# Rescheduling the post-mix norm and residual update, the last transposes of H, and the second gate-weight split

A Trainium2 kernel in raw Bass, reviewed for correctness before it was run.

## The reference

~~~python
import jax
import jax.numpy as jnp
from jax import lax
import numpy as np
D_MODEL = 1024
BATCH = 1
SEQ = 512
DEPTH = 1
HEAD_DIM = 64
NSA_HEADS = 6
NSA_KV_HEADS = 2
NSA_GROUP = NSA_HEADS // NSA_KV_HEADS
CMP_BLOCK = 32
CMP_STRIDE = 16
CMP_HIDDEN = 256
SLC_BLOCK = 64
SLC_TOPN = 8
WIN = 512
NSA_QB = 64
FORCE_SCORE = 1e9
DIL_PAIRS = ((128, 1), (512, 4), (2048, 16))
DIL_HPG = 2
DIL_HEADS = DIL_HPG * len(DIL_PAIRS)
DIL_QB = 128
HG_HEADS = 4
HG_DIM = 64
HG_CHUNK = 64
LB_TINY = 1e-30
D_FF = 4 * D_MODEL
PLE_DIM = 256
EPS = 1e-6
NEG = -1e30
NSA_Q_W = NSA_HEADS * HEAD_DIM
NSA_KV_W = NSA_KV_HEADS * HEAD_DIM
DIL_W = DIL_HEADS * HEAD_DIM
HG_W = HG_HEADS * HG_DIM
IN_WIDTHS = (NSA_Q_W,) + (NSA_KV_W,) * 6 + (3 * NSA_HEADS,) + (DIL_W,) * 3 + (HG_W,) * 4
IN_TOTAL = sum(IN_WIDTHS)
MIX_W = NSA_Q_W + DIL_W + HG_W
kernel_name = 'hybrid_nsa_dilated_hgrn2_parallel'
def _rmsnorm(x, g):
    xf = x.astype(jnp.float32)
    y = xf * lax.rsqrt(jnp.mean(xf * xf, axis=-1, keepdims=True) + EPS)
    return (y * g.astype(jnp.float32)).astype(x.dtype)
def _softmax_masked(s, mask):
    s = jnp.where(mask, s, NEG)
    m = jnp.max(s, axis=-1, keepdims=True)
    e = jnp.where(mask, jnp.exp(s - m), 0.0)
    den = jnp.maximum(jnp.sum(e, axis=-1, keepdims=True), 1e-30)
    return e / den, (m + jnp.log(den))[..., 0]
def _alibi_slopes():
    n = NSA_HEADS + DIL_HEADS
    s = 2.0 ** (-8.0 * np.arange(1, n + 1) / n)
    quads = s.reshape(-1, 4)
    nsa = quads[:, 2:].reshape(-1)
    dil = quads[:, :2].reshape(-1)
    return jnp.asarray(nsa, jnp.float32), jnp.asarray(dil, jnp.float32)
def _compress(x, pos, w1, w2):
    B, Hk, S, Dh = x.shape
    n_cmp = (S - CMP_BLOCK) // CMP_STRIDE + 1
    idx = np.arange(n_cmp)[:, None] * CMP_STRIDE + np.arange(CMP_BLOCK)[None, :]
    blocks = jnp.take(x, jnp.asarray(idx.reshape(-1)), axis=2).reshape(B, Hk, n_cmp, CMP_BLOCK, Dh) + pos
    flat = blocks.reshape(B, Hk, n_cmp, CMP_BLOCK * Dh)
    return jax.nn.silu(flat @ w1) @ w2
def _nsa(q, kc, vc, ks, vs, kw, vw, gate_logits, cmp_pos, cmp_w1, cmp_w2, slopes):
    f32 = jnp.float32
    B, S, _ = q.shape
    dt = q.dtype
    qh = q.reshape(B, S, NSA_KV_HEADS, NSA_GROUP, HEAD_DIM).transpose(0, 2, 3, 1, 4) * (HEAD_DIM ** -0.5)
    def kvh(t):
        return t.reshape(B, S, NSA_KV_HEADS, HEAD_DIM).transpose(0, 2, 1, 3)
    gates = jax.nn.sigmoid(gate_logits.astype(f32)).reshape(B, S, NSA_KV_HEADS, NSA_GROUP, 3).transpose(0, 2, 3, 1, 4)
    k_cmp = _compress(kvh(kc), cmp_pos[0], cmp_w1[0], cmp_w2[0])
    v_cmp = _compress(kvh(vc), cmp_pos[1], cmp_w1[1], cmp_w2[1])
    n_cmp = k_cmp.shape[2]
    n_slc = S // SLC_BLOCK
    k_top = min(SLC_TOPN, n_slc)
    cmp_start = np.arange(n_cmp) * CMP_STRIDE
    cmp_end = jnp.asarray(cmp_start + CMP_BLOCK - 1)
    cmp_ctr = jnp.asarray(cmp_start + 0.5 * (CMP_BLOCK - 1), f32)
    slc_start = np.arange(n_slc) * SLC_BLOCK
    overlap = jnp.asarray(((cmp_start[:, None] < slc_start[None, :] + SLC_BLOCK)
                           & (cmp_start[:, None] + CMP_BLOCK > slc_start[None, :])).astype(np.float32))
    ks_blk = kvh(ks).reshape(B, NSA_KV_HEADS, n_slc, SLC_BLOCK, HEAD_DIM)
    vs_blk = kvh(vs).reshape(B, NSA_KV_HEADS, n_slc, SLC_BLOCK, HEAD_DIM)
    kw_pad = jnp.pad(kvh(kw), ((0, 0), (0, 0), (WIN, 0), (0, 0)))
    vw_pad = jnp.pad(kvh(vw), ((0, 0), (0, 0), (WIN, 0), (0, 0)))
    sl = slopes.reshape(1, NSA_KV_HEADS, NSA_GROUP, 1, 1)
    b_idx = jnp.arange(B)[:, None, None, None]
    h_idx = jnp.arange(NSA_KV_HEADS)[None, :, None, None]
    blk_ids = jnp.arange(n_slc)
    def block(i):
        q0 = i * NSA_QB
        t = q0 + jnp.arange(NSA_QB)
        tf = t.astype(f32)
        qi = lax.dynamic_slice_in_dim(qh, q0, NSA_QB, axis=3)
        gi = lax.dynamic_slice_in_dim(gates, q0, NSA_QB, axis=3)
        s_c = jnp.einsum('bkgqd,bknd->bkgqn', qi, k_cmp).astype(f32) - sl * jnp.abs(tf[:, None] - cmp_ctr[None, :])
        p_c, _ = _softmax_masked(s_c, cmp_end[None, :] <= t[:, None])
        o_c = jnp.einsum('bkgqn,bknd->bkgqd', p_c.astype(dt), v_cmp)
        imp = jnp.einsum('bkgqn,nm->bkqm', p_c, overlap)
        cur = (t // SLC_BLOCK)[:, None]
        forced = (blk_ids[None, :] == 0) | (blk_ids[None, :] == cur) | (blk_ids[None, :] == cur - 1)
        valid = blk_ids[None, :] <= cur
        score = jnp.where(valid, jnp.where(forced, FORCE_SCORE, imp), -FORCE_SCORE)
        top_s, top_i = lax.top_k(score, k_top)
        k_sel = ks_blk[b_idx, h_idx, top_i]
        v_sel = vs_blk[b_idx, h_idx, top_i]
        pos = top_i[..., None] * SLC_BLOCK + jnp.arange(SLC_BLOCK)
        m_s = (top_s >= 0)[..., None] & (pos <= t[:, None, None])
        dist = tf[:, None, None] - pos.astype(f32)
        s_s = jnp.einsum('bkgqd,bkqjld->bkgqjl', qi, k_sel).astype(f32) - sl[..., None] * dist[:, :, None]
        shp = s_s.shape
        p_s, _ = _softmax_masked(s_s.reshape(shp[0], shp[1], shp[2], shp[3], -1),
                                 m_s.reshape(shp[0], shp[1], 1, shp[3], -1))
        o_s = jnp.einsum('bkgqjl,bkqjld->bkgqd', p_s.reshape(shp).astype(dt), v_sel)
        kwi = lax.dynamic_slice_in_dim(kw_pad, q0, NSA_QB + WIN, axis=2)
        vwi = lax.dynamic_slice_in_dim(vw_pad, q0, NSA_QB + WIN, axis=2)
        kp = q0 - WIN + jnp.arange(NSA_QB + WIN)
        rel = t[:, None] - kp[None, :]
        m_w = (kp[None, :] >= 0) & (rel >= 0) & (rel < WIN)
        s_w = jnp.einsum('bkgqd,bknd->bkgqn', qi, kwi).astype(f32) - sl * rel.astype(f32)
        p_w, _ = _softmax_masked(s_w, m_w)
        o_w = jnp.einsum('bkgqn,bknd->bkgqd', p_w.astype(dt), vwi)
        o = gi[..., 0:1] * o_c + gi[..., 1:2] * o_s + gi[..., 2:3] * o_w
        return o.astype(dt)
    out = lax.map(block, jnp.arange(S // NSA_QB))
    return out.transpose(1, 0, 4, 2, 3, 5).reshape(B, S, NSA_Q_W)
def _dilated(q, k, v, slopes):
    f32 = jnp.float32
    B, S, _ = q.shape
    dt = q.dtype
    def heads(t):
        return t.reshape(B, S, DIL_HEADS, HEAD_DIM).transpose(0, 2, 1, 3)
    qh = heads(q) * (HEAD_DIM ** -0.5)
    kh = heads(k)
    vh = heads(v)
    groups = []
    for g, (w, d) in enumerate(DIL_PAIRS):
        hs = slice(g * DIL_HPG, (g + 1) * DIL_HPG)
        groups.append((qh[:, hs], kh[:, hs], vh[:, hs], slopes[hs], w, d))
    def block(i):
        q0 = i * DIL_QB
        t = q0 + jnp.arange(DIL_QB)
        outs, lses = [], []
        for qg, kg, vg, sg, w, d in groups:
            n_keys = w // d + 1
            dist = jnp.arange(n_keys) * d
            pos = t[:, None] - dist[None, :]
            idx = jnp.maximum(pos, 0).reshape(-1)
            qi = lax.dynamic_slice_in_dim(qg, q0, DIL_QB, axis=2)
            ki = jnp.take(kg, idx, axis=2).reshape(B, DIL_HPG, DIL_QB, n_keys, HEAD_DIM)
            vi = jnp.take(vg, idx, axis=2).reshape(B, DIL_HPG, DIL_QB, n_keys, HEAD_DIM)
            s = jnp.einsum('bhqd,bhqjd->bhqj', qi, ki).astype(f32) - sg[None, :, None, None] * dist.astype(f32)
            p, lse = _softmax_masked(s, pos >= 0)
            outs.append(jnp.einsum('bhqj,bhqjd->bhqd', p.astype(dt), vi))
            lses.append(lse)
        alpha = jax.nn.softmax(jnp.stack(lses), axis=0)
        return jnp.concatenate([outs[g] * alpha[g][..., None].astype(dt) for g in range(len(outs))], axis=1)
    out = lax.map(block, jnp.arange(S // DIL_QB))
    return out.transpose(1, 0, 3, 2, 4).reshape(B, S, DIL_W)
def _hgrn2(q, f_logit, inp, g, lb):
    f32 = jnp.float32
    B, S, _ = q.shape
    dt = q.dtype
    def heads(t):
        return t.astype(f32).reshape(B, S, HG_HEADS, HG_DIM).transpose(0, 2, 1, 3)
    qh, flh, vh = heads(q), heads(f_logit), heads(inp)
    lbh = lb.astype(f32).reshape(1, HG_HEADS, 1, HG_DIM)
    log_f = jnp.logaddexp(jnp.log(lbh + LB_TINY), jnp.log1p(-lbh) + jax.nn.log_sigmoid(flh))
    kh = -jnp.expm1(log_f)
    nc = S // HG_CHUNK
    def chunks(t):
        return t.reshape(B, HG_HEADS, nc, HG_CHUNK, HG_DIM).transpose(2, 0, 1, 3, 4)
    ar = jnp.arange(HG_CHUNK)
    causal = (ar[:, None] >= ar[None, :])[:, :, None]
    def step(state, xs):
        qc, kc, vc, lfc = xs
        b = jnp.cumsum(lfc, axis=2)
        diff = jnp.where(causal, b[:, :, :, None, :] - b[:, :, None, :, :], 0.0)
        decay = jnp.where(causal, jnp.exp(diff), 0.0)
        a = jnp.einsum('bhtd,bhsd,bhtsd->bhts', qc, kc, decay)
        o = jnp.einsum('bhts,bhse->bhte', a, vc) + jnp.einsum('bhtd,bhde->bhte', qc * jnp.exp(b), state)
        b_last = b[:, :, -1:, :]
        new_state = jnp.exp(b_last[:, :, 0, :])[..., None] * state + jnp.einsum('bhsd,bhse->bhde', kc * jnp.exp(b_last - b), vc)
        return new_state, o
    s0 = jnp.zeros((B, HG_HEADS, HG_DIM, HG_DIM), f32)
    _, o = lax.scan(step, s0, (chunks(qh), chunks(kh), chunks(vh), chunks(log_f)))
    o = o.transpose(1, 2, 0, 3, 4).reshape(B, HG_HEADS, S, HG_DIM)
    o = o * lax.rsqrt(jnp.mean(o * o, axis=-1, keepdims=True) + EPS)
    o = o.transpose(0, 2, 1, 3).reshape(B, S, HG_W) * jax.nn.silu(g.astype(f32))
    return o.astype(dt)
def setup_inputs(seed: int = 0) -> dict:
    key = jax.random.key(seed)
    ks = jax.random.split(key, 18)
    f32 = jnp.float32
    def nrm(k, shape, fan_in):
        return jax.random.normal(k, shape, f32) * (fan_in ** -0.5)
    def gain(k, shape):
        return 1.0 + 0.05 * jax.random.normal(k, shape, f32)
    return {
        'x': jax.random.normal(ks[0], (BATCH, SEQ, D_MODEL), f32),
        'p': jax.random.normal(ks[1], (DEPTH, BATCH, SEQ, PLE_DIM), f32),
        'w_in': nrm(ks[2], (DEPTH, D_MODEL, IN_TOTAL), D_MODEL),
        'w_out': nrm(ks[3], (DEPTH, MIX_W, D_MODEL), MIX_W),
        'cmp_pos': 0.02 * jax.random.normal(ks[4], (DEPTH, 2, CMP_BLOCK, HEAD_DIM), f32),
        'cmp_w1': nrm(ks[5], (DEPTH, 2, CMP_BLOCK * HEAD_DIM, CMP_HIDDEN), CMP_BLOCK * HEAD_DIM),
        'cmp_w2': nrm(ks[6], (DEPTH, 2, CMP_HIDDEN, HEAD_DIM), CMP_HIDDEN),
        'hg_lb': 0.1 * jax.random.normal(ks[7], (DEPTH, HG_W), f32),
        'g_pre_mix': gain(ks[8], (DEPTH, D_MODEL)),
        'g_post_mix': gain(ks[9], (DEPTH, D_MODEL)),
        'g_pre_mlp': gain(ks[10], (DEPTH, D_MODEL)),
        'g_post_mlp': gain(ks[11], (DEPTH, D_MODEL)),
        'w_up': nrm(ks[12], (DEPTH, D_MODEL, D_FF), D_MODEL),
        'w_down': nrm(ks[13], (DEPTH, D_FF, D_MODEL), D_FF),
        'g_ple': gain(ks[14], (DEPTH, D_MODEL)),
        'w_ple_gate': nrm(ks[15], (DEPTH, D_MODEL, D_MODEL), D_MODEL),
        'w_ple_proj': nrm(ks[16], (DEPTH, PLE_DIM, D_MODEL), PLE_DIM),
    }
def reference(x, p, w_in, w_out, cmp_pos, cmp_w1, cmp_w2, hg_lb, g_pre_mix, g_post_mix,
              g_pre_mlp, g_post_mlp, w_up, w_down, g_ple, w_ple_gate, w_ple_proj):
    nsa_slopes, dil_slopes = _alibi_slopes()
    sm = jax.nn.softmax(hg_lb.astype(jnp.float32), axis=0)
    lower_bounds = jnp.maximum(jnp.cumsum(sm, axis=0) - sm[0:1], 0.0)
    split_pts = [int(v) for v in np.cumsum(IN_WIDTHS)[:-1]]
    h = x
    for l in range(DEPTH):
        hn = _rmsnorm(h, g_pre_mix[l])
        proj = hn @ w_in[l]
        (nq, nkc, nvc, nks, nvs, nkw, nvw, ngate, dq, dk, dv, hq, hf, hi, hg) = jnp.split(proj, split_pts, axis=-1)
        o_nsa = _nsa(nq, nkc, nvc, nks, nvs, nkw, nvw, ngate, cmp_pos[l], cmp_w1[l], cmp_w2[l], nsa_slopes)
        o_dil = _dilated(dq, dk, dv, dil_slopes)
        o_hg = _hgrn2(hq, hf, hi, hg, lower_bounds[l])
        mix = jnp.concatenate([o_nsa, o_dil, o_hg], axis=-1) @ w_out[l]
        h = h + _rmsnorm(mix, g_post_mix[l])
        hn = _rmsnorm(h, g_pre_mlp[l])
        u = jnp.square(jax.nn.relu(hn @ w_up[l]))
        h = h + _rmsnorm(u @ w_down[l], g_post_mlp[l])
        gate = jax.nn.sigmoid(_rmsnorm(h, g_ple[l]) @ w_ple_gate[l])
        h = h + (p[l] @ w_ple_proj[l]) * gate
    return h
_drawn_inputs = setup_inputs
def setup_inputs(seed=0):
    import zlib
    import numpy as np
    out = dict(_drawn_inputs(seed))
    spreads = {}
    factors = {'cmp_pos': 6.727, 'g_ple': 23.925}
    for name, (base, spread) in spreads.items():
        noise = np.random.default_rng([zlib.crc32(name.encode()), seed]).standard_normal(out[name].shape)
        drawn = base * np.exp(spread * noise) if base else spread * noise
        out[name] = jnp.asarray(drawn.astype(out[name].dtype))
    for name, factor in factors.items():
        out[name] = (out[name] * factor).astype(out[name].dtype)
    return out
~~~

## The kernel before

This version passed the check below.

Parts that the change does not touch are left out, as marked.

~~~python
import concourse.bass as bass
from concourse import mybir
from contextlib import ExitStack
import numpy as np
P = 128
SEQ, DM, DFF, PLE = 512, 1024, 4096, 256
TT = SEQ // P
KT = DM // P
HD = 64
NH, NKV, NG = 6, 2, 3
CB, CS, NC, NCP = 32, 16, 31, 32
DIL = 4
MIX_ORDER = (0, 1, 2, 6, 7, 3, 4, 5)
PAN = 2048
EPS = 1e-6
NEG = -1e30
X_SPLIT = -40.0
LOG_TINY = float(np.log(1e-30))
N_IN = 18
G_PT = N_IN - 1
G_PLE = G_PT + 1
G_OUT = G_PLE + 1
G_MLP = G_OUT + 4
EIGHTHS, PAIRED = 8, 3
SKIP = 8 * PAIRED + 2
D_GATE = G_MLP + 4 * EIGHTHS
G_GATE = D_GATE - SKIP
N_PANELS = D_GATE + 4
C_NQ, C_KC, C_KS, C_VS, C_KW, C_VW, C_GT = 0, 384, 640, 768, 896, 1024, 1152
C_DQ, C_DK, C_DV, C_HQ, C_HF, C_HI, C_HG = 1170, 1554, 1938, 2322, 2578, 2834, 3090
# ... lines 31 to 33 left out
TB_NSA = TB_D12 + 2 * 2 * D12W
TB_CMP = TB_NSA + NH * SEQ
TB_RST = TB_CMP + NKV * TT * NG * NCP
TB_W = TB_RST + SEQ
SRD = 3
LEVELS = (2, 4, 8, 16, 32, 64)
HGC = 64
# ... lines 41 to 76 left out
def build(nc, xn, xt, wst, gpre, gvec, gpost, pos, w2, ctab, lmask, eye, out):
    fp32, f32r, i32 = mybir.dt.float32, mybir.dt.float32r, mybir.dt.int32
    ALU, ACT, AX = mybir.AluOpType, mybir.ActivationFunctionType, mybir.AxisListType
    ctx = ExitStack()
    with ctx:
        def sb(name, shape, dt):
            return ctx.enter_context(nc.sbuf_tensor(name, shape, dt))
        def sem(name):
            return ctx.enter_context(nc.semaphore(name))
# ... lines 86 to 92 left out
        AW = 27304
        arena = sb("arena", [P, AW], fp32)
        PB = [ctx.enter_context(nc.psum_tensor(f"bank{i}", [P, 512], fp32)) for i in range(8)]
# ... lines 96 to 105 left out
        T = view(aT, 11 * SEQ).rearrange("p (j t) -> p j t", t=SEQ)
        Q0, KS, KW, DQ0, DK0 = 0, 3, 4, 5, 8
        V = view(take(5 * SEQ), 5 * SEQ).rearrange("p (v j e) -> p v j e", v=5, e=P)
        VS, VW, DV0 = 0, 1, 2
        HG = view(take(1024), 1024).rearrange("p (j t) -> p j t", j=2)
# ... lines 111 to 116 left out
        HQ = view(aX, 1024).rearrange("p (j t) -> p j t", j=2)
        HF = view(aX + 1024, 1024).rearrange("p (j t) -> p j t", j=2)
        HI = view(aX + 2048, 1024).rearrange("p (i c) -> p i c", i=TT)
        tA, tB, tC, tD = (view(aX + 3072 + 1024 * n, 1024) for n in range(4))
        AD = view(aX + 7168, 1024).rearrange("p (h n t) -> p h n t", h=2, t=HGC)
        KKT = tC.rearrange("p (i c) -> p i c", i=TT)
        ST = tD.rearrange("p (j e c) -> p j e c", j=2, c=8)
        DX = HF
        SQ, RS = tA.rearrange("p (j t) -> p j t", j=2), tC.rearrange("p (j t) -> p j t", j=2)
        PT = view(aX, 8192).rearrange("p (a k j t) -> p a k j t", a=2, k=NKV, j=TT)
        SR = view(aX + 8192, SRD * NKV * SEQ).rearrange("p (a n) -> p a n", a=SRD * NKV)
        PCT = HG.rearrange("p j t -> p (j t)").rearrange("p (k t) -> p k t", k=NKV)
        VN = HG.rearrange("p j t -> p (j t)").rearrange("p (t v e) -> p t v e", t=TT, v=2)
        DPT = view(aX, 4096).rearrange("p (h i n) -> p h i n", h=2, i=TT)
        XT = view(aX, 4096).rearrange("p (k t) -> p k t", t=SEQ)
        XN = view(aT, 4096).rearrange("p (i n) -> p i n", i=TT)
# ... lines 133 to 136 left out
        KCV = view(aC, 1024).rearrange("p (b t) -> p b t", b=2)
        KD = view(aC + 1024, 1024).rearrange("p (b a u) -> p b a u", b=2, a=2)
        CT = view(aC, 1984).rearrange("p (b m k n) -> p b m k n", b=2, m=16, k=NKV)
        CA = view(aC + 2048, 1024).rearrange("p (b k u) -> p b k u", b=2, k=NKV)
        GS = view(aC, 1024)
        CHN = view(aC + 1536, 512).rearrange("p (b j) -> p b j", b=2)
        CHS = view(aC + 2048, 512)
        PC = view(aC + 2048, 768)
        CHa = aC + 2816
        CH = view(CHa, 248).rearrange("p (b j n) -> p b j n", b=2, j=2)
# ... lines 147 to 149 left out
        PR = view(TB_NSA, 4096).rearrange("p (i n) -> p i n", i=TT)
        assert TB_NSA + 4096 <= TB_W
        at[0] = TB_W
        H = view(take(4096), 4096).rearrange("p (i n) -> p i n", i=TT)
        Y = view(take(4096), 4096).rearrange("p (i n) -> p i n", i=TT)
        EX = view(take(3072), 3072).rearrange("p (m j n) -> p m j n", m=3, j=2)
        aU = take(4096)
        aR = take(3 * PAN)
        U = view(aU, 4096).rearrange("p (k t) -> p k t", t=SEQ)
        TMP = view(0, 1024).rearrange("p (k t) -> p k t", k=4)
        ACC = {1: Y[:, 0:2, 0:512], 3: Y[:, 0:2, 512:1024], 2: Y[:, 2:4, 0:512], 6: Y[:, 2:4, 512:1024],
               4: EX[:, 0], 5: EX[:, 1], 7: EX[:, 2]}
        SLOT = [raw[:, 0, :], raw[:, 1, :]] + [view(aR + PAN * n, PAN) for n in range(3)]
# ... lines 163 to 165 left out
        LATE_AT = (2, 3, 4, 0)
        YG = view(aR, 4096).rearrange("p (i n) -> p i n", i=TT)
# ... lines 168 to 174 left out
        ident = ident_s[:, :]
        ss_a, bias_a, rs_y, rs_h, ss_h = (st[:, o:o + 8] for o in (0, 8, 16, 24, 48))
        eps, warm = st[:, 56:57], st[:, 57:58]
        rs_sq = st[:, 32:36]
# ... lines 179 to 183 left out
        R = tab[:, TB_RST:TB_RST + SEQ]
# ... lines 185 to 267 left out
        chT_mm = sem("chT_mm")
        chT_ev = sem("chT_ev")
        c2_mm = sem("c2_mm")
        c2_ev = sem("c2_ev")
        cs_mm = sem("cs_mm")
        cs_add = sem("cs_add")
        cs_ev = sem("cs_ev")
        cs_exp = sem("cs_exp")
        cs_p = sem("cs_p")
        ct_mm = sem("ct_mm")
        ct_ev = sem("ct_ev")
        s_mm = sem("s_mm")
        s_ev = sem("s_ev")
        p_exp = sem("p_exp")
        p_done = sem("p_done")
        t_mm = sem("t_mm")
        t_ev = sem("t_ev")
        pv_done = sem("pv_done")
        dpv_done = sem("dpv_done")
        y_mm = sem("y_mm")
        y_ev = sem("y_ev")
        eps_set = sem("eps_set")
        y_sq = sem("y_sq")
        y_first = sem("y_first")
        y_gain = sem("y_gain")
        y_rms = sem("y_rms")
        h_done = sem("h_done")
        h_sq = sem("h_sq")
        h_rms = sem("h_rms")
        h_rs = sem("h_rs")
        h_turned = sem("h_turned")
        x_hi = sem("x_hi")
        x_lo = sem("x_lo")
        gx_hi = sem("gx_hi")
        gx_lo = sem("gx_lo")
        up_hi = sem("up_hi")
        up_lo = sem("up_lo")
        dn_mm = sem("dn_mm")
        dn_ev = sem("dn_ev")
        z_done = sem("z_done")
        gt_mm = sem("gt_mm")
        gt_sig = sem("gt_sig")
        o_done = sem("o_done")
        jobs = []
        def t_job(g, c, dst, scale=1.0):
            jobs.append((g, "T", c, P, None, dst, scale))
        def b_job(g, w, t, parts):
            jobs.append((g, "B", 0, w, t, parts, 1.0))
        def h_job(g, b):
            jobs.append((g, "H", 0, b, None, CHN[0:2 * NC, b, :], 1.0))
        def q_job(g, c, j):
            t_job(g, c, T[:, Q0 + j, :], -HD ** -0.5)
        for j in range(2):
            t_job(0, j * P, HF[:, j, :])
        for j in range(2):
# ... lines 323 to 339 left out
        BANK = (0, 1, 2, 3, 0, 1, 2, 3, 0, 1, 2, 3, 1, 2, 3, 0, 1, 2, 3, 1, 0, 2)
# ... lines 341 to 348 left out
        SPREAD = panel_jobs[14] + panel_jobs[15] + panel_jobs[16] + panel_jobs[17]
        H_JOB = [n for n, j in enumerate(jobs) if j[1] == "H"]
        H_PANELS = range(6, 14)
        NARROW = (*H_PANELS, G_PT)
# ... lines 353 to 366 left out
        LEVEL_AT = {g: g - 2 for g in range(2, 9)}
        STATE = 7
        steps = [("scale0",), ("split", 1), ("norm0",), ("split", 2)]
        for g in range(14):
# ... lines 371 to 393 left out
            if g == 0:
                steps.append(("decay",))
            if g in LEVEL_AT and LEVEL_AT[g] + 2 <= 6:
                steps.append(("level", LEVEL_AT[g] + 2))
            if g == 5:
# ... lines 399 to 402 left out
        PAIRS = (3,)
        def last_use(g):
# ... lines 405 to 408 left out
            if g < G_OUT:
                return y_mm, 8
            if g < G_MLP:
                c = g - G_OUT
                return (half_done, 2 + c // 2) if c % 2 == 0 else (y_mm, 8 + 2 * c + 2)
            if g < G_GATE:
                c = g - G_MLP
# ... lines 416 to 422 left out
        QUAD = ((0, 0), (1, 1), (0, 1), (1, 0))
        units = [(g, b, i) for g in range(NG) for b in range(2) for i in (3, 0, 2, 1)]
        NU, N_ROWS = len(units), NKV * len(units)
        NA = NU + TT
        TRB, OB, FB = (4, 5), 6, 7
        V_AT = {u: u for u in range(8)}
        T_FROM = 8
        C_SCORES, C_TURN = 3, 11
        SPLIT_AT = {0: 15, 5: 16, 9: 17, 16: G_PLE}
        PRODUCTS = ((3, 0), (3, 1), (0, 0), (0, 1), (1, 0), (1, 1), (2, 0), (2, 1))
        PRODUCTS_BY = [min(8, max(0, u - 19) + max(0, u - 23)) for u in range(NA + 2)]
# ... lines 434 to 437 left out
        V_JOBS, T_JOBS = panel_jobs[14] + panel_jobs[15], panel_jobs[16] + panel_jobs[17]
# ... lines 439 to 449 left out
        QB = PB[4:] + PB[:4]
        DOB = (0, 1, 2)
        ENDS = [(n % TT, slice(n // TT * 512, (n // TT + 1) * 512), QB[n][:, :]) for n in range(7)]
        ENDS += [(3, slice(512 + 256 * a, 768 + 256 * a), QB[(7, 0)[a]][:, 0:256]) for a in range(2)]
        ORDER = (3, 6, 2, 1, 5, 4, 7)
        SUMS = (6, 2, 1, 5, 7)
# ... lines 456 to 461 left out
        USE = {key: n for n, key in enumerate(uses)}
        M_AT = {(q, i): 7 * q + n for q in range(PAIRED) for n, i in enumerate(ORDER)}
        SLOTS = [dict(P=0, Q=2, R=3, S=1, T=4)]
        for q in range(PAIRED):
            a = SLOTS[q]
            SLOTS.append(dict(P=a["T"], Q=a["S"], R=a["Q"], S=a["R"], T=a["P"]))
        assert SLOTS[PAIRED]["S"] == G_MLP % 2 and SLOTS[PAIRED]["T"] == (G_MLP + 1) % 2
        HOME = {"u0": "S", "u1": "T", "u2": "S", "u3": "T", "b12": "R", "b22": "Q", "b11": "S", "b21": "T"}
        PANEL = {"u0": 0, "u1": 1, "u2": 4, "u3": 5, "b11": 2, "b12": 3, "b21": 6, "b22": 7}
# ... lines 471 to 496 left out
        M_LEFT = {3: quarter_u(0, 0), 6: TMP, 2: quarter_u(1, 0), 1: TMP, 5: quarter_u(0, 0), 7: quarter_u(0, 1),
# ... lines 498 to 500 left out
        LAST = tuple((nh, t) for nh in range(2) for t in range(TT))
# ... lines 502 to 505 left out
        GATE_X = ((0, 0), (1, 0), (0, 1), (2, 0), (1, 1), (3, 0), (2, 1), (3, 1))
# ... lines 507 to 616 left out
        def _(act):
# ... lines 618 to 650 left out
            for step in steps:
# ... lines 652 to 758 left out
                elif step[0] == "nsa":
# ... lines 760 to 774 left out
                    def product_copy(n):
                        t, nh = PRODUCTS[n]
                        act.wait_ge(y_mm, n + 1)
                        nc.scalar.activation(PR[:, t, nh * 512:(nh + 1) * 512], PB[FB][:, :], ACT.Copy).then_inc(y_ev, 1)
                    for u in range(NA + 2):
# ... lines 780 to 820 left out
                        for grp, part in pieces(u):
                            if grp % 2 and part == TT - 1:
                                act.wait_ge(pv_done, grp + 1)
                                nc.scalar.activation(Uhi[:, grp // 2, :], PB[OB][:, :], ACT.Copy).then_inc(mix_hi, 1)
# ... lines 825 to 832 left out
            def rms_y(k):
                nc.scalar.activation(rs_y[:, k:k + 1], rs_y[:, k:k + 1], ACT.Sqrt, scale=1.0 / DM,
                                     bias=bias_a[:, k:k + 1]).then_inc(y_rms, 1)
            def turned():
# ... lines 837 to 843 left out
            def rms_h(a):
                act.wait_ge(eps_set, 1)
                for t in range(TT):
                    k = TT * a + t
                    act.wait_ge(h_done, k + 1)
                    junk = (squares0, squares)[a][:, 2:4, :].rearrange("p a n -> p (a n)")
                    nc.scalar.activation(junk, H[:, t, :], ACT.Square,
                                         accum_out=ss_h[:, k:k + 1]).then_inc(h_sq, 1)
                    act.wait_ge(h_sq, k + 1)
                    nc.scalar.activation(rs_h[:, k:k + 1], ss_h[:, k:k + 1], ACT.Sqrt, scale=1.0 / DM,
                                         bias=eps).then_inc(h_rms, 1)
            def gate_hi(c):
                g = G_GATE + c
                act.wait_ge(raw_in[g % 2], 16 * (g // 2 + 1))
# ... lines 858 to 865 left out
            for t in range(TT):
                act.wait_ge(y_mm, 8 + t + 1)
                nc.scalar.activation(squares0[:, t % 2, :], QB[t][:, :], ACT.Square,
                                     accum_out=ss_a[:, t:t + 1]).then_inc(y_sq, 1)
                act.wait_ge(y_sq, t + 1)
            use_high(0, "u0")
            for t in range(TT):
                act.wait_ge(y_mm, 12 + t + 1)
                nc.scalar.activation(squares0[:, t % 2, :], QB[4 + t][:, :], ACT.Square,
                                     accum_out=rs_y[:, t:t + 1]).then_inc(y_sq, 1)
                act.wait_ge(y_sq, 4 + t + 1)
                act.wait_ge(y_first, 1)
                rms_y(t)
# ... lines 879 to 938 left out
            act.wait_ge(m_mm, M_AT[p, 5] + 1)
            late_high(0, LATE_AT[0])
            square(q, 2)
            use_high(p, 7)
            square(q, 3)
            act.wait_ge(m_mm, M_AT[p, 4] + 1)
            hi(G_MLP, 16 * (G_MLP // 2 + 1))
            late_high(1, LATE_AT[1])
            late_high(2, LATE_AT[2])
            act.wait_ge(m_mm, M_AT[p, 7] + 1)
            late_high(3, LATE_AT[3])
            hi(G_MLP + 1, 16 * ((G_MLP + 1) // 2 + 1))
            for g in range(G_MLP + 2, G_MLP + 4):
                hi(g)
            for f in range(4):
                v = 8 * q + 4 + f
                act.wait_ge(f_mm, v + 1)
                nc.scalar.activation(U[:, 4 + f, :], QB[4 + f][:, :], ACT.Relu).then_inc(f_relu, 1)
                act.wait_ge(f_relu, v + 1)
                nc.scalar.activation(U[:, 4 + f, :], U[:, 4 + f, :], ACT.Square).then_inc(f_sq, 1)
                late_high(4 + f, f)
                if f % 2:
                    hi(G_MLP + 4 + f // 2)
            gate_hi(0)
            act.wait_ge(h_rs, 1)
            for n, (nh, t) in enumerate(LAST):
                k, acc = TT + t, (ss_a, rs_y)[nh]
                if n == 3:
                    gate_hi(1)
                if n in (6, 7):
                    gate_x_high(n - 6, 0)
                act.wait_ge(dn_ev, 1 + 8 + n + 1)
                nc.scalar.activation(squares[:, n % 2, :], Y[:, t, nh * 512:(nh + 1) * 512], ACT.Square,
                                     scale=rs_sq[:, t:t + 1], accum_out=acc[:, k:k + 1]).then_inc(y_sq, 1)
                act.wait_ge(y_sq, 8 + n + 1)
                if nh:
                    act.wait_ge(y_first, 1 + t + 1)
                    rms_y(k)
            gate_x_high(0, 1)
            gate_x_high(2, 0)
            gate_x_high(1, 1)
            gate_x_high(3, 0)
            gate_x_high(2, 1)
            gate_x_high(3, 1)
            rms_h(1)
            for c in range(2, 4):
                gate_hi(c)
            act.wait_ge(h_rs, 2)
            for n, (t, c, bank) in enumerate(ENDS):
                act.wait_ge(gt_mm, n + 1)
                if n >= 4:
                    act.wait_ge(o_done, n - 3)
                nc.scalar.activation(Gsig[:, n % 4, 0:c.stop - c.start], bank, ACT.Sigmoid,
                                     scale=rs_h[:, TT + t:TT + t + 1]).then_inc(gt_sig, 1)
        @block.vector
        def _(dve):
            seq = [0]
            def link(ins):
                seq[0] += 1
                ins.then_inc(dve_seq, 1)
                dve.wait_ge(dve_seq, seq[0])
            def lo(g, count=None):
                dve.wait_ge(hi_done, g + 1 if count is None else count)
                nc.vector.tensor_tensor(Wlo[:, wsl(g), :], raw[:, g % 2, :], Whi[:, wsl(g), :].bitcast(fp32),
                                        ALU.subtract).then_inc(lo_done, 1)
            V2 = nc.vector
            def use_low(q, name):
                n = USE[q, name]
                dve.wait_ge(use_hi, n + 1)
                V2.tensor_tensor(Wlo[:, (n + 1) % 2, :], use_ready(q, name)[1], Whi[:, (n + 1) % 2, :].bitcast(fp32),
# ... lines 1009 to 1021 left out
            def left_sum(q, i):
                n = 5 * q + SUMS.index(i)
                dve.wait_ge(f_sq, 8 * q + (4 if i == 6 else 8))
                if n:
                    dve.wait_ge(usum, n)
                if i == 6 and q:
                    dve.wait_ge(op_lo, 2 * M_AT[q - 1, 1] + 2)
                elif i in (1, 5):
# ... lines 1030 to 1050 left out
            def level_args(lev):
# ... lines 1052 to 1054 left out
                L = LEVELS[lev - 1]
# ... lines 1056 to 1061 left out
            def level_products(lev):
# ... lines 1063 to 1065 left out
                L = LEVELS[lev - 1]
# ... lines 1067 to 1070 left out
            def scale_rows(n, bank):
# ... lines 1072 to 1077 left out
                for i in range(TT):
                    c = slice(i * P, (i + 1) * P)
                    ins = V2.scalar_tensor_tensor(out=dst[:, c].rearrange("p (r u) -> p u r", u=32),
                                                  in0=bank[:, c].rearrange("p (u r) -> p u r", r=DIL), scalar=scale,
# ... lines 1082 to 1084 left out
            for step in steps:
# ... lines 1086 to 1186 left out
                elif step[0] == "cmp_im2col":
                    dve.wait_ge(cmp_in, 8 * 16)
                    last = None
                    for b in range(2):
                        for k in range(NKV):
                            for mh in range(2):
                                src = CA[:, b, k, :].rearrange("p (n m) -> p m n", m=8)[:, :, mh:mh + NC]
                                bias = pos_s[:, b, 8 * mh:8 * mh + 8].unsqueeze(2).broadcast_to([P, 8, NC])
                                ins = V2.tensor_tensor(CT[:, b, 8 * mh:8 * mh + 8, k, :], src, bias, ALU.add)
                                if b == 1 and k == 1 and mh == 1:
                                    ins.then_inc(ct_done, 1)
                elif step[0] == "hidden_gate":
# ... lines 1199 to 1205 left out
                elif step[0] == "nsa":
# ... lines 1207 to 1285 left out
                    for u in range(NA + 2):
# ... lines 1287 to 1326 left out
                        for grp, part in pieces(u):
                            if grp in (1, 3) and part == TT - 1:
                                mix_lo_part(grp // 2, 2 + grp // 2 + 1)
                    dve.wait_ge(mix_hi, 6)
# ... lines 1331 to 1341 left out
                for k in range(KT):
                    dve.wait_ge(x_hi, k + 1)
                    V2.scalar_tensor_tensor(out=Xlo[:, k, :], in0=QB[k][:, :], scalar=gvec_s[:, 0, k:k + 1],
                                            in1=Xhi[:, k, :].bitcast(fp32), op0=ALU.mult,
                                            op1=ALU.subtract).then_inc(x_lo, 1)
            def gate_x_low(t, half):
                dve.wait_ge(gx_hi, GATE_X.index((t, half)) + 1)
                V2.tensor_tensor(gate_x(Wlo, t, half), QB[4 * half + t][:, :], gate_x(Whi, t, half).bitcast(fp32),
                                 ALU.subtract).then_inc(gx_lo, 1)
            def gate_lo(c):
                g = G_GATE + c
                dve.wait_ge(hi_done, g + 1)
                for k in range(4):
                    ins = V2.scalar_tensor_tensor(out=Xlo[:, 4 * (c % 2) + k, :], in0=raw[:, g % 2, k * 512:(k + 1) * 512],
                                                  scalar=gate_scale(c, k),
                                                  in1=Xhi[:, 4 * (c % 2) + k, :].bitcast(fp32), op0=ALU.mult,
                                                  op1=ALU.subtract)
                ins.then_inc(lo_done, 1)
            for g in range(G_OUT + 2, G_OUT + 4):
                lo(g)
            dve.wait_ge(res_in, 32)
            for t in range(TT):
                dve.wait_ge(y_sq, t + 1)
                V2.tensor_tensor(Y[:, t, 0:512], QB[t][:, :], gain0[:, 0:512], ALU.mult).then_inc(y_gain, 1)
            V2.tensor_scalar(bias_a[:, 0:TT], ss_a[:, 0:TT], 1.0 / DM, EPS, ALU.mult, ALU.add).then_inc(y_first, 1)
            use_low(0, "u0")
            for t in range(TT):
                dve.wait_ge(y_sq, 4 + t + 1)
                V2.tensor_tensor(Y[:, t, 512:1024], QB[4 + t][:, :], gain0[:, 512:1024], ALU.mult).then_inc(y_gain, 1)
                dve.wait_ge(y_rms, t + 1)
                link(V2.reciprocal(rs_y[:, t:t + 1], rs_y[:, t:t + 1]))
                dve.wait_ge(y_gain, 4 + t + 1)
                V2.scalar_tensor_tensor(out=H[:, t, :], in0=Y[:, t, :], scalar=rs_y[:, t:t + 1], in1=H[:, t, :],
                                        op0=ALU.mult, op1=ALU.add).then_inc(h_done, 1)
            turned()
            use_low(0, "u1")
            dve.wait_ge(h_rms, TT)
            link(V2.reciprocal(rs_h[:, 0:TT], rs_h[:, 0:TT]))
            V2.tensor_tensor(rs_sq, rs_h[:, 0:TT], rs_h[:, 0:TT], ALU.mult).then_inc(h_rs, 1)
            for q in range(PAIRED):
                p = q - 1
                if q:
                    accumulate(p, 1)
                    use_low(p, 5)
                    left_low(p, 4, 1)
                    left_low(p, 7, 0)
                    weight_sum(p, "S", "T", "S", ALU.subtract, ("b21",), 4)
                    use_low(q, "u1")
                    weight_sum(p, "T", "T", "Q", ALU.add, (), 5)
                    accumulate(p, 5)
                    use_low(p, 4)
                    left_low(p, 7, 1)
                use_low(q, "u2")
                if q:
                    accumulate(p, 4)
                    use_low(p, 7)
                else:
                    use_low(q, "u3")
                left_low(q, 3, 0)
                left_low(q, 3, 1)
                left_sum(q, 6)
# ... lines 1403 to 1477 left out
            def finish(t):
                k = TT + t
                dve.wait_ge(y_rms, k + 1)
                link(V2.reciprocal(rs_y[:, k:k + 1], rs_y[:, k:k + 1]))
                link(V2.tensor_tensor(rs_y[:, k:k + 1], rs_y[:, k:k + 1], rs_sq[:, t:t + 1], ALU.mult))
                dve.wait_ge(y_gain, 8 + LAST.index((1, t)) + 1)
                V2.scalar_tensor_tensor(out=H[:, t, :], in0=YG[:, t, :], scalar=rs_y[:, k:k + 1], in1=H[:, t, :],
                                        op0=ALU.mult, op1=ALU.add).then_inc(h_done, 1)
            for n, (nh, t) in enumerate(LAST):
                k, base = TT + t, 8
# ... lines 1488 to 1493 left out
                if nh:
                    dve.wait_ge(y_sq, 8 + LAST.index((0, t)) + 1)
                    V2.tensor_scalar(bias_a[:, k:k + 1], ss_a[:, k:k + 1], 1.0 / DM, EPS, ALU.mult,
                                     ALU.add).then_inc(y_first, 1)
# ... lines 1498 to 1525 left out
        def _(pe):
# ... lines 1527 to 1540 left out
            def w_out_part(c, ts):
# ... lines 1542 to 1546 left out
                for t in ts:
                    for k in order:
                        if c == 0 and k == 2:
                            pe.wait_ge(mix_lo, 5)
                        if c == 0 and t == 2 and k == order[0]:
                            pe.wait_ge(mix_lo, 5)
                        last = three(QB[4 * nh + t][:, :], M(MIX_ORDER[4 * kh + k], slice(t * P, (t + 1) * P)),
                                     W(g, k * 512, (k + 1) * 512), kh == 0 and k == order[0], kh == 1 and k == 3)
                    if kh == 1:
                        last.then_inc(y_mm, 1)
                if kh == 0 and (c or 0 in ts):
                    last.then_inc(half_done, 1)
            for step in steps:
# ... lines 1560 to 1693 left out
                elif step[0] == "nsa":
                    def scores(u):
# ... lines 1696 to 1703 left out
                        for k in range(NKV):
                            r = slice(k * HD, (k + 1) * HD)
                            mm(PB[2 * (u % 2) + k][:, 0:(i + 1) * P], T[r, Q0 + g, i * P:(i + 1) * P],
                               T[r, (KS, KW)[b], 0:(i + 1) * P], start=True, stop=True).then_inc(s_mm, 1)
                    def dil_scores(u):
                        i = u - NU
                        q, a = slice(i * P, (i + 1) * P), P if i == 0 else 0
                        pe.wait_ge(s_ev, NKV * (u - 1))
                        if i == 0:
                            pe.wait_ge(*evac_of(last_plain(len(jobs))))
                            pe.wait_ge(*evac_of(last_scaled(len(jobs))))
                        halves = [(hh, slice(hh * HD, (hh + 1) * HD), PB[2 * (u % 2) + hh]) for hh in range(2)]
                        for hh, p, bank in halves:
                            mm(bank[:, a:256], T[p, DQ0, q],
                               T[p, DK0, i * P + a - P:(i + 1) * P], start=True, stop=True)
                        for g in range(1, 3):
                            for r in range(DIL):
                                for hh, p, bank in halves:
                                    last = mm(bank[32 * r:32 * r + 32, 128 + g * P:256 + g * P],
                                              T[p, DQ0 + g, i * P + r:(i + 1) * P:DIL], T[p, DK0 + g, r:SEQ:DIL],
                                              start=True, stop=True)
                                    if g == 2 and r == DIL - 1:
                                        last.then_inc(s_mm, 1)
                    def product(n):
# ... lines 1728 to 1730 left out
                        for k in range(2):
                            last = three(PB[FB][:, :], W(G_PT, 1024 + k * SEQ + t * P, 1024 + k * SEQ + (t + 1) * P),
                                         W(G_PLE, k * DM + c, k * DM + c + 512), k == 0, k == 1)
                        last.then_inc(y_mm, 1)
                    def near_values(i):
                        pe.wait_ge(t_ev, NKV * (NU + i + 1))
                        pe.wait_ge(s_ev, NKV * (NA - 1))
                        for blk in (1, 0)[:i + 1]:
                            for hh in range(2):
                                c = slice(hh * HD, (hh + 1) * HD)
                                mm(PB[DOB[0]][c, i * P:(i + 1) * P], V[:, DV0, i + blk - 1, c],
                                   DPT[:, hh, i, blk * P:(blk + 1) * P], start=(blk == 1), stop=(blk == 0 or i == 0))
                    def far_values():
                        pe.wait_ge(v_in, 256)
                        for g in range(1, 3):
                            for r in range(DIL):
                                for hh in range(2):
                                    c = slice(hh * HD, (hh + 1) * HD)
                                    o = 128 + g * P + 32 * r
                                    last = mm(PB[DOB[g]][c, r * P:(r + 1) * P], V[:, DV0 + g, r, c],
                                              DPT[:, hh, :, o:o + 32], start=True, stop=True)
                        last.then_inc(dpv_done, 1)
                    def spread(u):
                        if u == 0:
                            pe.wait_ge(rs_done, 1)
                        for n, k in fill_of[u]:
# ... lines 1757 to 1761 left out
                            if kind == "T":
                                c += k * (P if g in NARROW else 256)
                                last = three(PB[FB][:, :], W(g, c, c + P), X(k, slice(0, SEQ)), k == 0, k == KT - 1)
                            else:
                                last = three(PB[FB][:, 0:256], X(k, slice(t * P, (t + 1) * P)),
                                             W(g, k * 256, (k + 1) * 256), k == 0, k == KT - 1)
                            if k == KT - 1:
# ... lines 1769 to 1782 left out
                    def cmp_scores():
                        pe.wait_ge(c2_ev, 4)
                        pe.wait_ge(s_ev, NKV * C_SCORES)
                        for i in range(TT):
                            for g in range(NG):
                                o = (i * NG + g) * NCP
                                for k in range(NKV):
                                    r = slice(k * HD, (k + 1) * HD)
                                    last = mm(PB[k][:, o:o + NCP], T[r, Q0 + g, i * P:(i + 1) * P], kcT[r, :],
                                              start=True, stop=True)
                                    if i == TT - 1 and g == NG - 1:
                                        last.then_inc(cs_mm, 1)
                    def turn_cmp():
# ... lines 1796 to 1818 left out
                    def values(grp, s):
# ... lines 1820 to 1824 left out
                        for k in range(NKV):
                            last = mm(PB[OB][k * HD:(k + 1) * HD, s * P:SEQ], V[:, (VS, VW)[b], s, k * HD:(k + 1) * HD],
                                      PT[:, grp % 2, k, s, s * P:SEQ], start=(b == 0 and s == 0), stop=False)
                        if b == 1 and s == TT - 1:
                            for k in range(NKV):
                                last = mm(PB[OB][k * HD:(k + 1) * HD, :], vcR[32 * g:32 * g + NCP, k, :],
# ... lines 1831 to 1840 left out
                                cmp_mlp()
                        elif u < NA:
                            dil_scores(u)
                        for n in products_at(u)[0:1]:
                            product(n)
                        if u == C_TURN:
                            turn_cmp()
                        if u == NA + 1:
                            near_values(0)
                            near_values(1)
                            pe.wait_ge(y_ev, 8)
                            w_out_part(0, (3, 2))
                        if u >= 2:
                            transposes(u - 2)
                        for n in products_at(u)[1:]:
                            product(n)
                        for grp, part in pieces(u):
                            values(grp, part)
                    near_values(2)
                    near_values(3)
                    far_values()
                    w_out_part(0, (0, 1))
            w_out_part(1, range(TT))
            w_out_part(2, range(TT))
            w_out_part(3, range(TT))
            def turn_h():
                for t in range(TT):
                    pe.wait_ge(h_done, t + 1)
                    for k, u in [(k, t) for k in range(4 + t)] + [(4 + t, u) for u in range(t + 1)]:
                        last = nc.tensor.transpose(QB[k][:, u * P:(u + 1) * P], H[:, u, k * P:(k + 1) * P], ident)
                        if t == TT - 1 and u == TT - 1:
                            last.then_inc(h_turned, 1)
            def turn_gate(t):
                pe.wait_ge(h_done, TT + t + 1)
                for half in range(2):
                    for k in range(4):
                        last = nc.tensor.transpose(QB[4 * half + t][:, k * P:(k + 1) * P],
                                                   H[:, t, (4 * half + k) * P:(4 * half + k + 1) * P], ident)
                    last.then_inc(h_turned, 1)
            turn_h()
            def use_w(n, a, b):
                return Whi[:, (n + 1) % 2, a:b], Wlo[:, (n + 1) % 2, a:b]
            def up_products(q, c):
                n = USE[q, f"u{c}"]
                pe.wait_ge(use_lo, n + 1)
                for f in range(2 * c, 2 * c + 2):
                    v = 8 * q + f
                    if v >= 4:
                        pe.wait_ge(f_relu, v - 3)
                    for k in range(KT):
                        if v == 0:
                            pe.wait_ge(x_lo, k + 1)
                        o = k * 256 + (f % 2) * P
                        done = three(QB[v % 4][:, :], use_w(n, o, o + P), X(k, slice(0, SEQ)), k == 0, k == KT - 1)
                    done.then_inc(f_mm, 1)
            def seventh(q, i):
                n, m = USE[q, i], M_AT[q, i]
# ... lines 1898 to 1929 left out
            for nh in range(2):
# ... lines 1931 to 1940 left out
                for k, t in order:
                    if nh == 0 and t == 2:
                        pe.wait_ge(up_lo, k + 1)
                    if nh == 0 and (k, t) == (0, 0):
                        pe.wait_ge(m_acc, 14 * PAIRED)
                    left = tuple(b[:, LATE_AT[k], t * P:(t + 1) * P] for b in (Uhi, Ulo))
# ... lines 1947 to 1949 left out
            for f in range(4):
# ... lines 1951 to 1953 left out
                for k in range(KT):
                    o = k * 256 + (f % 2) * P
                    done = three(QB[4 + f][:, :], W(g, o, o + P), X(k, slice(0, SEQ)), k == 0, k == KT - 1)
                done.then_inc(f_mm, 1)
            pe.wait_ge(dn_ev, 8 + 1)
            order = [(0, t, k) for t in range(2) for k in range(3)] + [(0, t, 3) for t in range(2)]
            order += [(nh, t, k) for nh, t in LAST[2:] for k in range(4)]
            for nh, t, k in order:
                if (nh, t) == (0, 0):
                    pe.wait_ge(up_lo, 4 + k + 1)
                if t == 0 and k == 0:
                    pe.wait_ge(lo_done, G_GATE - 1 + nh)
                if (nh, t, k) == (1, 3, 0):
# ... lines 1967 to 1972 left out
            def gate_part(c, t, bank, a, b):
                kh = c % 2
                for k in range(4):
                    x = tuple(gate_x(v, t, kh)[:, k * P:(k + 1) * P] for v in (Whi, Wlo))
                    w = tuple(v[:, 4 * kh + k, a:b] for v in (Xhi, Xlo))
                    last = three(bank[:, 0:b - a], x, w, kh == 0 and k == 0, kh == 1 and k == 3)
                return last
            for c in range(4):
# ... lines 1981 to 1983 left out
                for t in range(TT):
                    if c < 2:
                        pe.wait_ge(gx_lo, GATE_X.index((t, kh)) + 1)
                    if nh and t == TT - 1:
                        pe.wait_ge(gt_sig, 1)
                        for a, bank in enumerate((QB[7], QB[0])):
# ... lines 1990 to 1998 left out
                    elif t == TT - 1:
                        last.then_inc(half_done, 1)
                    if c == 0 and t < 2:
                        turn_gate(2 + t)
def panels(w_in, w_out, cmp_w1, w_up, w_down, w_gate, w_ple, p):
# ... lines 2004 to 2056 left out
def kernel(**inputs):
# ... lines 2058 to 2080 left out
    for name in arrays:
        arrays[name] = _np.ascontiguousarray(arrays[name])
        args.append(nc.dram_tensor(name, arrays[name].shape, _mybir.dt.from_np(arrays[name].dtype),
                                   kind="ExternalInput").ap())
    args.append(nc.dram_tensor("out", (SEQ, DM), _mybir.dt.float32, kind="ExternalOutput").ap())
# ... lines 2086 to 2089 left out
~~~

## The change

The change shortens the serial stretch between the output projection and the MLP. VectorE begins the gain multiply on the second half of the mix as soon as TensorE finishes a bank, while ScalarE squares that bank. The last row tile of H is updated in two column halves, so TensorE can start transposing the front half on a new semaphore, `h_front`. ScalarE's `gate_hi(1)` moves behind most of the gate transposes' evacuation, so that it no longer delays the squares of the post-MLP norm.

~~~diff
--- before.py
+++ after.py
@@ -291,8 +291,9 @@
         y_first = sem("y_first")
         y_gain = sem("y_gain")
         y_rms = sem("y_rms")
         h_done = sem("h_done")
+        h_front = sem("h_front")
         h_sq = sem("h_sq")
         h_rms = sem("h_rms")
         h_rs = sem("h_rs")
         h_turned = sem("h_turned")
@@ -962,10 +963,8 @@
             gate_hi(0)
             act.wait_ge(h_rs, 1)
             for n, (nh, t) in enumerate(LAST):
                 k, acc = TT + t, (ss_a, rs_y)[nh]
-                if n == 3:
-                    gate_hi(1)
                 if n in (6, 7):
                     gate_x_high(n - 6, 0)
                 act.wait_ge(dn_ev, 1 + 8 + n + 1)
                 nc.scalar.activation(squares[:, n % 2, :], Y[:, t, nh * 512:(nh + 1) * 512], ACT.Square,
@@ -977,8 +976,9 @@
             gate_x_high(0, 1)
             gate_x_high(2, 0)
             gate_x_high(1, 1)
             gate_x_high(3, 0)
+            gate_hi(1)
             gate_x_high(2, 1)
             gate_x_high(3, 1)
             rms_h(1)
             for c in range(2, 4):
@@ -1365,15 +1365,17 @@
                 V2.tensor_tensor(Y[:, t, 0:512], QB[t][:, :], gain0[:, 0:512], ALU.mult).then_inc(y_gain, 1)
             V2.tensor_scalar(bias_a[:, 0:TT], ss_a[:, 0:TT], 1.0 / DM, EPS, ALU.mult, ALU.add).then_inc(y_first, 1)
             use_low(0, "u0")
             for t in range(TT):
-                dve.wait_ge(y_sq, 4 + t + 1)
+                dve.wait_ge(y_mm, 12 + t + 1)
                 V2.tensor_tensor(Y[:, t, 512:1024], QB[4 + t][:, :], gain0[:, 512:1024], ALU.mult).then_inc(y_gain, 1)
                 dve.wait_ge(y_rms, t + 1)
                 link(V2.reciprocal(rs_y[:, t:t + 1], rs_y[:, t:t + 1]))
                 dve.wait_ge(y_gain, 4 + t + 1)
-                V2.scalar_tensor_tensor(out=H[:, t, :], in0=Y[:, t, :], scalar=rs_y[:, t:t + 1], in1=H[:, t, :],
-                                        op0=ALU.mult, op1=ALU.add).then_inc(h_done, 1)
+                for c in (slice(0, 512), slice(512, 1024)) if t == TT - 1 else (slice(0, 1024),):
+                    V2.scalar_tensor_tensor(out=H[:, t, c], in0=Y[:, t, c], scalar=rs_y[:, t:t + 1], in1=H[:, t, c],
+                                            op0=ALU.mult, op1=ALU.add).then_inc(*((h_front, 1) if c.stop == 512 else
+                                                                                  (h_done, 1)))
             turned()
             use_low(0, "u1")
             dve.wait_ge(h_rms, TT)
             link(V2.reciprocal(rs_h[:, 0:TT], rs_h[:, 0:TT]))
@@ -1864,10 +1866,12 @@
             w_out_part(2, range(TT))
             w_out_part(3, range(TT))
             def turn_h():
                 for t in range(TT):
-                    pe.wait_ge(h_done, t + 1)
+                    pe.wait_ge(*((h_front, 1) if t == TT - 1 else (h_done, t + 1)))
                     for k, u in [(k, t) for k in range(4 + t)] + [(4 + t, u) for u in range(t + 1)]:
+                        if t == TT - 1 and k == 4:
+                            pe.wait_ge(h_done, TT)
                         last = nc.tensor.transpose(QB[k][:, u * P:(u + 1) * P], H[:, u, k * P:(k + 1) * P], ident)
                         if t == TT - 1 and u == TT - 1:
                             last.then_inc(h_turned, 1)
             def turn_gate(t):
~~~

## The check

The check is the build for the chip, then a run in the instruction-level simulator with its race detector on. The run must end, and the outputs must be finite and agree with the reference within bounds. The ways it can end:

A. it passes
B. a data race: two accesses to the same memory (SBUF, PSUM or DRAM) that nothing orders, a PSUM bank conflict among them
C. a semaphore race: a wait that different increments can meet, or an increment or clear that is not ordered with a wait and can change what the wait sees
D. deadlock or hang: instructions wait on each other for ever, whether the build finds the cycle, the simulator stops, or the run times out
E. NaN or inf turns up in an output or on the way
F. wrong values: finite, but they differ from the reference by more than the check allows
G. a read of memory that was never written or still holds another tile's data, or an access out of bounds
H. the build refuses the kernel: no space, an operand or instruction that the hardware rules do not allow, or a check of the builder such as low-precision accumulation
I. the chip stops the program with an error

## The review, before the run

**Second-half gain (least trusted).** The old code was `dve.wait_ge(y_sq, 4 + t + 1)`. The new one is `dve.wait_ge(y_mm, 12 + t + 1)`.

- The count is right. The products give `y_mm` 8, `w_out_part(1)` brings it to 12, and `w_out_part(3)` gives 13 to 16, one per finished bank `QB[4 + t]`. TensorE's writes are therefore ordered before the read.
- ScalarE waits on the same value, `act.wait_ge(y_mm, 12 + t + 1)`, and then squares `QB[4 + t][:, :]`. VectorE multiplies `QB[4 + t][:, :]` by `gain0`. Both read all 128 partitions and all 512 columns of one bank, and nothing now orders the two.
- The remaining waits do not help. `y_rms` and `y_gain` come after the VectorE read. `use_low(0, "u0")` waits only on `use_hi`, which ScalarE raises before its first square of this group.
- The overlap is real. Once `use_high` and `use_low` have finished, both engines can be parked on `y_mm` 13 and start together.
- No bytes are written by either side, so an ordinary read/write race rule would stay quiet. The Trainium skill's PSUM page, however, counts ScalarE-read with VectorE-read on one bank and quadrant as a collision.
- The untouched first half still has `dve.wait_ge(y_sq, t + 1)` before the same kind of read. That wait carries no data for the multiply and appears to keep the engines off one bank. Likewise, the final gate tile is split over `QB[7]` and `QB[0]` instead of two halves of one bank.

**Split update of H.**
- Only `t == 3` yields two slices. Stop 512 raises `h_front` and stop 1024 raises `h_done`, so `h_done` still gains one per tile.
- `rms_h` waits for `h_done` 4, raised by the later of two VectorE instructions. Passing code already relies on that in-order completion, since `gate_lo` increments only on its last instruction.
- In `turn_h` at `t == 3` the list is k = 0..6 with u = 3, then k = 7. Columns for k = 0..3 lie in 0:512, covered by `h_front`. `pe.wait_ge(h_done, TT)` runs at k = 4, before any back-half read.
- The early transposes write `QB[0..3]`, whose readers finished before `h_done` 3. TensorE's reads and VectorE's concurrent write are disjoint columns.
- `QB[4 + t]` is overwritten only after `h_done` `t + 1`, which follows both `y_rms` and the gain multiply.

**Moved `gate_hi(1)`.**
- The `hi_done` order stays `gate_hi(0)`, `(1)`, `(2)`, `(3)`; `gate_x_high` is tracked by `gx_hi`, the semaphore `gate_x_low` waits on.
- ScalarE now first needs `gate_x_high(3, 0)`, hence `turn_gate(3)`, which TensorE runs after gate part (0, 1). That part needs `gx_lo` for (1, 0), but not panel 1.
- The chain closes if VectorE calls `gate_lo(1)` before `gate_x_low(0, 0)` or `(1, 0)`. That call is not shown, so a deadlock cannot be wholly excluded.
- Later gate panels reuse the raw slot only later, so the delay alone makes no cycle.

**Semaphores, numerics, shapes.** `h_front` has one increment and one wait value, and `y_mm` has only TensorE increments. The arithmetic is unchanged, every column of H is written once, and the slices stay in range. NaN, wrong values or a refused operand have no visible source.

The verdict turns on whether the detector treats two unordered reads of one PSUM bank as a conflict. The surrounding waits suggest that it does.

A 0.30, B 0.54, C 0.02, D 0.09, E 0.01, F 0.01, G 0.01, H 0.01, I 0.01

Forecast: B

## The result

The version failed with a data race.

~~~text
PsumBankConflict: PSUM bank conflict (core 0): Activation READ(bank0) and the earlier DVE READ(bank0) both use PSUM bank 0, partitions 0-31, and nothing orders them: the earlier instruction is DVE instruction #406 and engine Activation is only synchronized with DVE instructions through #399. Two engines may not access one 2048-byte PSUM bank within the same 32-partition quadrant at the same time, reads included and whether or not their bytes overlap (here partitions 0-127 on DVE and 0-127 on Activation): the bank is one single-ported RAM per partition and the hardware does not arbitrate. On trn2 the NEFF runs to completion and NRT reports TRAINIUM_NC_ERROR_TYPE_PSUM_COLLISION (NRT_EXEC_COMPLETED_WITH_ERR, code 1004), a colliding read can return corrupted data and a colliding Activation or DVE write is mostly dropped; measured for every pairing of a PE write, an Activation read or write and a DVE read or write in one block, clean across quadrants and across banks. Order the two with a semaphore wait, or put them on different banks. (neuron-cc's scheduler fences such pairs, in a pass concourse does not run; Tile serializes the accesses to each PSUM bank.)
Prior Instruction I-2074 : DVE TensorTensor wait:S[y_mm]>=13 out=[dt.float32@arena_set+10368:[[27304, 128], [1, 512]]] in=[dt.float32@bank0_set:[[512, 128], [1, 512]], dt.float32@arena_set+17536:[[27304, 128], [1, 512]]] op=AluOpType.mult  update:S[y_gain]++1
Current Instruction I-755 : ACT Activation wait:S[y_mm]>=13 out=[dt.float32@arena_set+19072:[[27304, 128], [1, 512]], dt.float32@st_set+16:[[64, 128], [1, 1]]] in=[dt.float32@bank0_set:[[512, 128], [1, 512]], 0, 1, 0] func=ActivationFunctionType.Square  update:S[y_sq]++1
~~~

## The repair

A later version passed the same check. Against the failing version:

~~~diff
--- before.py
+++ after.py
@@ -1360,19 +1360,19 @@
             for g in range(G_OUT + 2, G_OUT + 4):
                 lo(g)
             dve.wait_ge(res_in, 32)
             for t in range(TT):
                 dve.wait_ge(y_sq, t + 1)
                 V2.tensor_tensor(Y[:, t, 0:512], QB[t][:, :], gain0[:, 0:512], ALU.mult).then_inc(y_gain, 1)
             V2.tensor_scalar(bias_a[:, 0:TT], ss_a[:, 0:TT], 1.0 / DM, EPS, ALU.mult, ALU.add).then_inc(y_first, 1)
             use_low(0, "u0")
             for t in range(TT):
-                dve.wait_ge(y_mm, 12 + t + 1)
+                dve.wait_ge(y_sq, 4 + t + 1)
                 V2.tensor_tensor(Y[:, t, 512:1024], QB[4 + t][:, :], gain0[:, 512:1024], ALU.mult).then_inc(y_gain, 1)
                 dve.wait_ge(y_rms, t + 1)
                 link(V2.reciprocal(rs_y[:, t:t + 1], rs_y[:, t:t + 1]))
                 dve.wait_ge(y_gain, 4 + t + 1)
                 for c in (slice(0, 512), slice(512, 1024)) if t == TT - 1 else (slice(0, 1024),):
                     V2.scalar_tensor_tensor(out=H[:, t, c], in0=Y[:, t, c], scalar=rs_y[:, t:t + 1], in1=H[:, t, c],
                                             op0=ALU.mult, op1=ALU.add).then_inc(*((h_front, 1) if c.stop == 512 else
                                                                                   (h_done, 1)))
             turned()
~~~

## Why

**The fault.** VectorE's second-half loop now waits for the producer only:

`dve.wait_ge(y_mm, 12 + t + 1)`
`V2.tensor_tensor(Y[:, t, 512:1024], QB[4 + t][:, :], gain0[:, 512:1024], ALU.mult).then_inc(y_gain, 1)`

ScalarE waits for the same count and reads the same bank:

`act.wait_ge(y_mm, 12 + t + 1)`
`nc.scalar.activation(squares0[:, t % 2, :], QB[4 + t][:, :], ACT.Square,`

**The arithmetic.** At t = 0 both waits are `y_mm` >= 13. `QB = PB[4:] + PB[:4]` makes `QB[4]` the tensor `PB[0]`, named `bank0`. The tool shows just this pair. One is a DVE TensorTensor with `wait:S[y_mm]>=13` that reads `bank0_set` and updates `y_gain`. The other is an ACT Activation with the same wait and the same input, func Square, that updates `y_sq`. Both cover partitions 0-127 and all 512 columns.

TensorE's one increment releases both engines, and neither waits for the other. The waits on `y_rms` and `y_gain` in VectorE's loop come after its bank read. ScalarE's `act.wait_ge(y_first, 1)` comes after its own read. The message says the same: ScalarE is synchronized with VectorE only through #399, while the multiply is #406. Neither instruction writes a byte of the bank, but the rule counts reads of one bank and quadrant.

Trips 1 to 3 have the same shape on `QB[5]`, `QB[6]` and `QB[7]`. At t = 1 VectorE has waited for `y_rms` 1, but ScalarE's square of `QB[5]` comes after that increment, so the pair is still unordered. The tool stopped at the first pair.

**Why the earlier version passed.** `dve.wait_ge(y_sq, 4 + t + 1)` held VectorE until ScalarE's square of that bank was complete. The wait carries no data, since the multiply does not use the sum of squares. Its work was to keep two readers off one bank. It also covered TensorE's write, because the square itself waits on `y_mm`.

**The repair.** It changes one line, restoring `dve.wait_ge(y_sq, 4 + t + 1)`. At t = 0 `y_sq` reaches 5 when the square of `QB[4]` completes, and counts 6 to 8 serve the later trips. This orders the two reads in all four trips, so it cures the conflict and does not merely silence the check. The price is the overlap the change was after: the multiply again follows the square.

**What had no part in it.** The repair keeps `h_front`, the split update of the last tile of H, the changed waits in `turn_h` and the moved `gate_hi(1)`. That version passed, so none of these fails the check. The reversed order, VectorE first with ScalarE waiting on `y_gain`, is not run.

**Not settled.** The evidence does not say which instruction #399 is. It also does not say how long the two reads would overlap in time.

## On a chip

By the Trainium skill's PSUM page, yes: a ScalarE read and a VectorE read overlapping on one bank and quadrant raise `PSUM_COLLISION` (status 1004), and the colliding readers mostly get wrong data, which here would feed both the sums of squares and the gained half of Y. The page measured streams of sixteen back-to-back accesses per engine, whereas this kernel has one read per engine released by the same `y_mm` count, so how often it would hit on a chip is not run.

## The review in hindsight

The review found the fault and chose the right letter. The deciding step was "Both read all 128 partitions and all 512 columns of one bank, and nothing now orders the two", followed by the check that `y_rms`, `y_gain` and `use_hi` all fail to order them. It also saw that the untouched first half keeps `dve.wait_ge(y_sq, t + 1)` before the same kind of read, a wait that carries no data for the multiply.

Its doubt was whether the checker counts two reads, and it gave A 0.30 on that account. The tool's "reads included" settles it.

It left a deadlock through `gate_hi(1)` open at 0.09 because the VectorE calls that would close the chain are left out above. The repaired version keeps that move and passes, which closes the question. It worked out only the t = 0 start in numbers; trips 1 to 3 are unordered in the same way.

## What to carry to other kernels

When a wait on another consumer is replaced by a wait on the producer, ask whether the old wait also kept two engines off one PSUM bank. On PSUM, two reads by ScalarE and VectorE need an order just as a read and a write do, by bank and 32-partition quadrant. A wait whose data the instruction does not use may be there only for the bank: before removing it, list every engine that touches that bank from the producer's increment up to and including the bank's next write.
